# A change to a kernel

A Trainium2 kernel in raw Bass. Each change is traced through the code before it is run; then its result is given, and at the end why.

## The inputs

From the reference program:

~~~python
D_MODEL = 1024
BATCH = 1
SEQ = 1024
DEPTH = 1
CTX_LEN = 256
GRID_W = 64
GDN_HEADS = 4
GDN_DK = 128
GDN_DV = 128
GDN_CONV = 5
GDN_CHUNK = 64
DIFF_HEADS = 4
DIFF_DK = 64
DIFF_DV = 2 * DIFF_DK
Q_BLOCK = 128
ROPE_THETA = 10000.0
D_MIX = GDN_HEADS * GDN_DV + DIFF_HEADS * DIFF_DV
GDN_QK = GDN_HEADS * GDN_DK
GDN_QKV = 2 * GDN_QK + GDN_HEADS * GDN_DV
GDN_Z = GDN_HEADS * GDN_DV
GDN_GATES = 2 * GDN_HEADS
GDN_COLS = GDN_QKV + GDN_Z + 2 * GDN_GATES
DIFF_QK = DIFF_HEADS * 2 * DIFF_DK
DIFF_COLS = 2 * DIFF_QK + DIFF_HEADS * DIFF_DV
IN_COLS = GDN_COLS + DIFF_COLS
MOE_GROUPS = 4
EXPERTS_PER_GROUP = 8
N_EXPERTS = MOE_GROUPS * EXPERTS_PER_GROUP
TOPK_IN_GROUP = 2
D_EXPERT = 512
EXPERT_BLOCK = 128
LN_EPS = 1e-5
NORM_EPS = 1e-6
kernel_name = 'hybrid_gdn_diffattn_hmoe_block'
~~~

The reference program's inputs, by name, type and shape:

~~~text
x: float32 [1, 1024, 1024]
c: float32 [1, 1024]
ctx: float32 [1, 256, 1024]
c_ctx: float32 [1024]
w_ada: float32 [1, 1024, 6144]
b_ada: float32 [1, 6144]
w_in: float32 [1, 1024, 3600]
conv_w: float32 [1, 5, 1536]
gdn_a_log: float32 [1, 2, 4]
gdn_dt_bias: float32 [1, 2, 4]
gdn_norm_w: float32 [1, 128]
diff_lambda: float32 [1, 4, 64]
diff_norm_w: float32 [1, 128]
w_out: float32 [1, 1024, 1024]
ln1_g: float32 [1, 1024]
ln1_b: float32 [1, 1024]
w_router_group: float32 [1, 1024, 4]
b_router_group: float32 [1, 4]
w_router_expert: float32 [1, 1024, 32]
b_router_expert: float32 [1, 32]
w_expert_gate: float32 [1, 32, 1024, 512]
w_expert_up: float32 [1, 32, 1024, 512]
w_expert_down: float32 [1, 32, 512, 1024]
ln2_g: float32 [1, 1024]
ln2_b: float32 [1, 1024]
~~~

## The kernel

This version passes the check below. Parts that the changes do not touch are left out, as marked.

~~~python
import math
from contextlib import ExitStack, contextmanager
import numpy as np
import concourse.bass as bass
from concourse import mybir
F32 = mybir.dt.float32
I32 = mybir.dt.int32
F32R = mybir.dt.float32r
ALU = mybir.AluOpType
ACT = mybir.ActivationFunctionType
AX = mybir.AxisListType.X
P = 128
D = 1024
KD = D // P
SEQ, CTX = 1024, 256
TL, TC = SEQ // P, CTX // P
# ... lines 17 to 19 left out
HD = H * P
DK = 64
NC = 512
CONV = 5
NMOD = 6 * D
NG, NE, EG = 4, 32, 8
DE = 512
SUB = 32
SUBS = P // SUB
QUADS = 2 * SEQ // P + NE // SUBS
BLOCKS = QUADS * SUBS
RANKS = BLOCKS + 4
# ... lines 32 to 37 stand in the diff
HOT = 229312 - 4 * 4 * KD * DE
COLD = HOT - 4 * 2 * KD * DE
ALPHA = 2.0 ** 0.25
LN_EPS, NORM_EPS = 1e-5, 1e-6
# ... lines 42 to 47 left out
G_DECAY, G_NEGC, G_EGC, G_ETOT, G_TAIL = range(GATE_KINDS)
# ... lines 49 to 51 left out
        self.eng, self.sem, self.base, self.n = eng, sem, 0, 0
# ... lines 53 to 67 left out
class Machine:
    def __init__(self, nc, dram):
        self.nc, self.dram = nc, dram
        self.top, self.limit = 16512, 229312
        self.high = 229312 - 4 * (H * TOK + TT * HD + TT * 16)
        self.psum = nc.alloc_psum_tensor("psum", [P, 8 * NC], F32)
        self.keep = {}
    def sb(self, name, shape, dt=F32):
        size = 4 * int(np.prod(shape[1:]))
        t = self.nc.alloc_sbuf_tensor_at(name, shape, dt, offset=self.top)
        self.top += -(-size // 32) * 32
        assert self.top <= self.limit, f"{name} ends at {self.top}"
        return t
    def bank(self, b, n=NC, at=0):
        return self.psum[:, b * NC + at:b * NC + at + n]
    def sem(self, name, lasting=False):
        s = self.nc.alloc_semaphore(name)
        if not lasting:
            self.phase_sems.append(s)
        return s
    def scratch(self, name, shape, dt=F32):
        self.dram[name] = self.nc.dram_tensor(name, shape, dt, kind="Internal").ap()
# ... lines 90 to 92 left out
        last = nc.tensor.matmul(out, a, b, start=(first and n == 0), stop=(final and n == 2))
# ... lines 94 to 100 left out
def layer_norm_stats(nc, dve, link, st, mv, src, plain=False):
    for c in range(2):
        last = nc.vector.bn_stats(st[:, c, :], src[:, c * NC:(c + 1) * NC])
    link(last, plain=plain)
# ... lines 105 to 110 left out
        self.m, self.g, self.bank, self.ring, self.part = m, g, bank, ring, part
# ... lines 112 to 138 left out
                                          m.keep["ident"][at:at + 32, at:at + 2], start=True, stop=True, tile_position=(at, 0))
# ... lines 140 to 149 left out
        here = self.m.keep["modT"][:, scale * KD:(scale + 1) * KD, :]
        return self.m.nc.vector.tensor_scalar(here, here, 1.0, None, ALU.add)
def normed_input(m):
# ... lines 153 to 156 left out
    small = m.sb("small", [P, SMALL])
    m.spare["choice"] = m.top
    csil = m.keep["csil"] = m.sb("csil", [P, KD, 32])
    m.keep.update(mask=mask, modT=modT, ident=mask[:, 0, :], ones=mask[:, 1, :], tri=[mask[:, 2, :], mask[:, 3, :]],
                  before=mask[:, 4, :], neg=[mask[:, 5, :], mask[:, 6, :]])
    m.keep.update(small=small, eps_ln=small[:, 68:69], eps_norm=small[:, 69:70])
    ident = m.keep["ident"]
# ... lines 164 to 181 left out
    st = m.sb("ln_st", [P, 2, 6])
    mv = [m.sb(f"ln_mv{u}", [P, 2]) for u in range(TT)]
    sd = [m.sb(f"ln_sd{u}", [P, 1]) for u in range(TT)]
# ... lines 185 to 188 left out
    stats, std, shifted, normed, turned = (m.sem("x_" + n) for n in ("stats", "std", "shifted", "normed", "turned"))
    low_kept, high_kept, headed, by_act, rested = (m.sem("x_" + n) for n in ("low_kept", "high_kept", "headed", "by_act", "rested"))
    own = m.sem("x_dve_link")
# ... lines 192 to 200 left out
    with nc.Block() as block:
        @block.sync
        def _(sp):
            def load(t):
                sp.dma_start(xt[t][:, :], x[t]).then_inc(loaded[t], 16)
            load(0)
            sp.dma_start(craw[:, :, :], d["c_cols"].rearrange("p (k r) -> p k r", r=2)).then_inc(c_loaded, 16)
            sp.dma_start(small[:, :], d["small"]).then_inc(small_loaded, 16)
            load(1)
            sp.dma_start(mask[:, :, :], d["masks"].rearrange("p (s n) -> p s n", n=P)).then_inc(small_loaded, 16)
            for t in range(2, 7):
                load(t)
            for k in range(KD):
                if k < 3:
                    load(7 + k)
                ada.load(sp, k)
                if k == 3:
                    sp.dma_start(part[:, :], d["b_rows"][:, 0:PIECE]).then_inc(part_loaded, 16)
                    load_head(m, sp, 0)
            load_head(m, sp, 1)
        @block.gpsimd
        def _(pool):
            nc.gpsimd.memset(csil[:, :, :], 0.0).then_inc(c_zeroed, 1)
        @block.scalar
        def _(act):
            def deviation(t):
                act.wait_ge(stats, t + 1)
                nc.scalar.activation(sd[t][:, :], mv[t][:, 1:2], ACT.Sqrt, bias=m.keep["eps_ln"]).then_inc(std, 1)
            def norm(t):
                act.wait_ge(shifted, t + 1)
                nc.scalar.activation(xt[t][:, :], xt[t][:, :], ACT.Identity, scale=sd[t][:, :], bias=nb[t][:, :]).then_inc(normed, 1)
# ... lines 232 to 257 left out
        def _(pe):
            def turn(t):
                pe.wait_ge(normed, t + 1)
                if t >= 3:
                    pe.wait_ge(low_kept, t - 2)
                    pe.wait_ge(high_kept, t - 2)
                for k in range(KD):
                    last = nc.tensor.transpose(turned_x(t, k < LOW_K)[:, k % LOW_K, :], xt[t][:, k * P:(k + 1) * P], ident)
                last.then_inc(turned, 1)
            pe.wait_ge(small_loaded, 32)
            pe.wait_ge(c_ready, 1)
            for t in range(TT):
                turn(t)
                if t >= 4:
                    ada.multiply(pe, t - 4)
            for k in range(TT - 4, KD):
                ada.multiply(pe, k)
            pe.wait_ge(low_kept, TT)
            pe.wait_ge(high_kept, TT)
            ada.turn(pe, range(4), COLS)
            pe.wait_ge(wm_split, 1)
            for k in range(KD):
                pe.wait_ge(rested, k + 1)
                for b in range(2):
                    here = slice(b * NC, (b + 1) * NC)
                    last = split_product(nc, m.bank(b), (wm_head[0][:, k, :], wm_rest[0][:, k, :]),
                                         (hT_head[:, k, here], hT_rest[:, k, here]), k == 0, k == KD - 1)
            last.then_inc(proj, 1)
        @block.vector
        def _(dve):
# ... lines 288 to 292 left out
            def shift(t):
                dve.wait_ge(std, t + 1)
                link(nc.vector.reciprocal(sd[t][:, :], sd[t][:, :]))
                nc.vector.scalar_tensor_tensor(nb[t][:, :], mv[t][:, 0:1], -1.0, sd[t][:, :], ALU.mult, ALU.mult).then_inc(shifted, 1)
# ... lines 297 to 317 left out
            nc.vector.tensor_tensor(wm_rest[0][:, :, :], wm[0][:, :, :], wm_head[0][:, :, :], ALU.subtract).then_inc(wm_split, 1)
# ... lines 319 to 333 left out
    m.top = m.after_hT
# ... lines 335 to 356 left out
def delta_inputs(m):
    nc, d, ident, hT_head, hT_rest = (m.nc, m.dram, m.keep["ident"], m.keep["hT_head"], m.keep["hT_rest"])
# ... lines 359 to 366 left out
    top = m.top
# ... lines 368 to 374 left out
    m.limit = m.wm_at
# ... lines 376 to 383 left out
    sd = m.sb("ssd", [P, TT])
# ... lines 385 to 389 left out
    turned, kept, summed, rooted = m.sem("c_turned"), m.sem("c_kept"), m.sem("c_summed"), m.sem("c_rooted")
    normed, returned, rekept = m.sem("c_normed"), m.sem("c_returned"), m.sem("c_rekept")
    own = m.sem("c_dve_link")
# ... lines 393 to 402 left out
        def _(sp):
            for c in range(1, PARTS):
                if c >= 2:
                    sp.wait_ge(proj, c - 1)
                    load_head(m, sp, c)
                if c in (1, 2):
                    load_tail(m, sp, c - 1)
        @block.gpsimd
        def _(pool):
            for u in range(2):
                for at in (0, gap + SEQ, 2 * gap + TOK):
                    last = nc.gpsimd.memset(padded[u][:, at:at + gap], 0.0)
            last.then_inc(zeroed, 1)
            for c in range(PARTS):
                u, h = c % 2, c % H
                if c >= H:
                    pool.wait_ge(normed if c < QK else kept, c + 1)
                    src = nrm[u] if c < QK else raw[u]
                    dst = d["k" if c < QK else "v"][:, :, h * P:(h + 1) * P].rearrange("t p n -> p t n")
                    pool.dma_start(dst, src[:, :, :]).then_inc(tok_stored[u], 16)
                if c < QK:
                    pool.wait_ge(rekept, groups(c + 1))
                    pool.dma_start(d["qT" if c < H else "kT"][h], back[:, 0:tiles(c) * P]).then_inc(ch_stored, 16)
            for u in range(2):
                pool.wait_ge(tok_stored[u], tok_count(PARTS, u))
            pool.wait_ge(ch_stored, 16 * QK)
# ... lines 429 to 576 left out
    m.top = top
def token_inputs(m):
    nc, d, ident = m.nc, m.dram, m.keep["ident"]
    hT, wt, wt_rest = (m.keep["hT_head"], m.keep["hT_rest"]), m.keep["wt"], m.keep["wt_rest"]
    top, m.limit = m.top, m.high
# ... lines 582 to 603 left out
    g_loaded, g_own, folded, softened, gated, sums, rows_kept, rows_stored_, tailed, exped, exped_e, decayed = (
# ... lines 605 to 612 left out
    read, roped, turned, turned_kept = (m.sem("d_" + n) for n in ("read", "roped", "turned", "turned_kept"))
# ... lines 614 to 625 left out
    own = m.sem("d_dve_link")
    stores = [(Q, t) for t in range(TL)] + [(Z, t) for t in range(TL)]
    def gate(k, r):
# ... lines 629 to 640 left out
    with nc.Block() as block:
# ... lines 642 to 694 left out
        def _(pool):
            for part in ada:
                for k in range(KD):
                    if part is ada[1] and k < 2:
                        pool.wait_ge(ada[0].product, KD - 1 + k)
                    part.load(pool, k)
            for r in range(2):
                ahead.mask_row(pool, r, 0)
# ... lines 703 to 823 left out
        def _(dve):
# ... lines 825 to 834 left out
            def halves(ap):
# ... lines 836 to 867 left out
            def step_gates():
                A, B = range(2)
                g_link = Link(dve, g_own)
                cp, ts = nc.vector.tensor_copy, nc.vector.tensor_scalar
# ... lines 872 to 898 left out
    m.top = top
# ... lines 900 to 931 left out
        row = self.m.dram["gc_rows"][r, s * H:(s + 1) * H, :].rearrange("h n -> (h n)").unsqueeze(0).to_broadcast([P, HD])
        sp.dma_start(self.rowb[r][s % 2][:, :, :].rearrange("p h n -> p (h n)"), row).then_inc(self.row_loaded[r][s % 2], 16)
    def load_k(self, sp, r, s):
        here = slice(self.tile(r, s) * P, (self.tile(r, s) + 1) * P)
# ... lines 936 to 938 left out
        row = self.rowb[r][s % 2][:, :, :]
# ... lines 940 to 947 left out
def delta_rule(m):
    nc, d = m.nc, m.dram
    G, ahead = m.keep["G"], m.keep["ahead"]
    m.top = m.base
    top = m.top
# ... lines 953 to 970 left out
    m.top = m.keep["wt_at"][3]
# ... lines 972 to 977 left out
    zeroed, own = m.sem("e_zeroed"), m.sem("e_dve_link")
# ... lines 979 to 1027 left out
    with nc.Block() as block:
# ... lines 1029 to 1116 left out
        def _(pe):
# ... lines 1118 to 1122 left out
            def blocks(out, places, lhsT, rhs):
                for h in range(H):
                    for i, o in places:
                        last = mm(out[quarter(o), h, :], lhsT(h, i, o), rhs(h, i), start=True, stop=True,
                                  tile_position=(i * B32, o * B32))
# ... lines 1128 to 1181 left out
            def P6(r, s):
                dve_inv.wait(pe, "X5", r, s)
                a, z = half(earlier(r)), half(later(r))
                for h in range(H):
                    last = mm(heads(A(r), B64)[z, h, :], at[r][s % 2][a, h, z], T64[r][a, h, :], start=True, stop=True,
                              tile_position=(a.start, z.start))
                pe_inv.done(last, "P6", r, s)
            def Y6(r, s):
                act_inv.wait(pe, "P6", r, s)
                a, z = half(earlier(r)), half(later(r))
                for h in range(H):
                    last = mm(heads(B(r), B64)[a, h, :], p64[r][z, h, :], TTf[r][s % 2][z, h, z], start=True, stop=True,
                              tile_position=(z.start, a.start))
# ... lines 1195 to 1307 left out
        def _(dve):
            tt, cp, stt = nc.vector.tensor_tensor, nc.vector.tensor_copy, nc.vector.scalar_tensor_tensor
# ... lines 1310 to 1394 left out
    m.top = top
# ... lines 1396 to 1402 left out
        self.v = {n: m.sb("r_" + n, [P, TL]) for n in "gmax tie m1 m2".split()}
        self.desc = {NG: m.keep["small"][:, 0:4], EG: m.keep["small"][:, 4:12]}
        self.own, self.linked = m.sem("r_choice", lasting=True), 0
    def choose(self, dve, a, z):
        nc, n = self.m.nc, z - a
        tt, red = nc.vector.tensor_tensor, nc.vector.tensor_reduce
        here = slice(a, z)
        link = Link(dve, self.own)
        link.base = self.linked
# ... lines 1412 to 1451 left out
        self.own = m.sem("g_mix_link", lasting=True)
        self.joined, self.rooted, self.normed, self.turned, self.kept, self.rested, self.summed = (
            m.sem("g_" + n, lasting=True) for n in ("joined", "rooted", "normed", "turned", "kept", "rested", "summed"))
# ... lines 1455 to 1478 left out
        self.m.nc.scalar.activation(ms, ms, ACT.Sqrt, bias=self.m.keep["eps_norm"], scale=1.0 / P).then_inc(self.rooted, 1)
    def mix(self, dve, t):
        u, tt = t % 2, self.m.nc.vector.tensor_tensor
        link = Link(dve, self.own)
        link.base = self.linked
# ... lines 1484 to 1496 left out
            last = m.nc.tensor.transpose(m.psum[:, k * P:(k + 1) * P], self.Y[t % 2][:, k, :], m.keep["ident"])
# ... lines 1498 to 1511 left out
def attention(m):
    nc, d, ident = m.nc, m.dram, m.keep["ident"]
    dkT, dv = m.keep["dkT"], m.keep["dv"]
    m.top = m.base
# ... lines 1516 to 1519 left out
    m.after = m.top
# ... lines 1521 to 1527 left out
    top = m.top
# ... lines 1529 to 1552 left out
    mixed, summed, tile_kept = m.sem("f_mixed"), m.sem("f_summed"), m.sem("f_tile_kept")
    turned, kept = ([m.sem(f"f_{n}{g}") for g in range(3)] for n in ("turned", "kept"))
    own = m.sem("f_dve_link")
# ... lines 1556 to 1561 left out
    with nc.Block() as block:
        @block.sync
        def _(sp):
            sp.dma_start(lamr[:, :, :], d["rep_lambda"].rearrange("p (a n) -> p a n", n=DK)).then_inc(lam_loaded, 16)
            def load(t):
                sp.wait_ge(scored[0], H * (t - 1))
                sp.wait_ge(scored[1], H * (t - 1))
                sp.dma_start(qT[t % 2][:, :, :], d["dqT"][t].rearrange("p (h n) -> p h n", h=H)).then_inc(q_loaded[t % 2], 16)
            def store(t):
                sp.wait_ge(tile_kept, t + 1)
                sp.dma_start(d["od"][t], ob[t % 2][:, :, :].rearrange("p h n -> p (h n)")).then_inc(stored[t % 2], 16)
            for r in range(2):
                sp.wait_ge(m.keep["o_stored"][r], 16 * TL)
            for dst, src in ((nw[:, :], d["norm_cols"]),
                             (rep_mod[:, :], d["mod_rows"][2:3, :].to_broadcast([P, D])),
                             (w_out[:, :, :], d["w_out"].rearrange("(k p) n -> p k n", p=P))):
                sp.dma_start(dst, src).then_inc(w_loaded, 16)
            for t in range(TL):
                if t + 2 < TL:
                    load(t + 2)
                store(t)
                if 2 <= t < 4:
                    sp.wait_ge(stored[t - 2], 16)
                    outputs.load(sp, t - 2)
            for u in range(2):
                sp.wait_ge(stored[u], 16 * (TL // 2))
        @block.gpsimd
        def _(pool):
            pool.wait_ge(w_loaded, 48)
            nc.gpsimd.tensor_scalar(nw[:, 1:2], nw[:, 1:2], 1.0 - LAM_INIT, None, ALU.mult).then_inc(nw_ready, 1)
            for k in range(KD):
                nc.gpsimd.tensor_tensor(w_out[:, k, :], w_out[:, k, :], rep_mod[:, :], ALU.mult).then_inc(w_scaled, 1)
# ... lines 1594 to 1689 left out
        def _(dve):
# ... lines 1691 to 1722 left out
            def keep_tile(t):
# ... lines 1724 to 1727 left out
                nc.vector.tensor_tensor(ob[u][:, :, :], m.bank(7).rearrange("p (h n) -> p h n", h=H),
                                        r1[u][:, :].unsqueeze(2).to_broadcast([P, H, P]), ALU.mult).then_inc(tile_kept, 1)
            for n in range(-1, HEADS + 2):
# ... lines 1731 to 1743 left out
                if n in REST_AT:
                    k = REST_AT.index(n)
                    dve.wait_ge(w_headed, k + 1)
                    nc.vector.tensor_tensor(w_rest[:, k, :], w_out[:, k, :], w_head[:, k, :], ALU.subtract).then_inc(w_rested, 1)
# ... lines 1748 to 1753 left out
    m.top = top
def mixed_output(m):
    nc, d, ident, modT = m.nc, m.dram, m.keep["ident"], m.keep["modT"]
    raw = m.keep["raw"] = {"hidden": nc.alloc_sbuf_tensor_at("raw_hidden", [P, SLOTS, 2, KD, DE], F32, offset=COLD)}
    lg, w_head, w_rest = (m.keep[n] for n in ("lg", "w_out_head", "w_out_rest"))
    top, m.top, m.limit = m.top, m.high, 229312
    rep_ln = m.sb("rep_ln", [P, 2, D])
    w_route = m.sb("w_route", [P, KD, NG + NE])
    m.top, m.limit = top, m.keep["outputs_at"]
# ... lines 1763 to 1771 left out
    xt, x1, xn = (twice(n, [P, D]) for n in ("xt", "x1", "xn"))
    st = m.sb("g_st", [P, 2, 6])
    mv, sd = ([twice(f"{n}{w}", [P, k]) for w in R2] for n, k in (("mv", 2), ("sd", 1)))
    x_loaded, x1_stored, xn_stored = ([m.sem(f"g_{n}{u}") for u in R2] for n in ("x_loaded", "x1_stored", "xn_stored"))
    projected, taken = m.sem("g_projected"), m.sem("g_taken")
    stats, std = ([m.sem(f"g_{n}{w}") for w in R2] for n in ("stats", "std"))
# ... lines 1778 to 1784 left out
    with nc.Block() as block:
        @block.sync
        def _(sp):
# ... lines 1788 to 1791 left out
            def store_x1(t):
                sp.wait_ge(shaped, t + 1)
                sp.dma_start(d["x1"][t], x1[t % 2][:, :]).then_inc(x1_stored[t % 2], 16)
# ... lines 1795 to 1798 left out
            sp.dma_start(rep_ln[:, :, :], d["rep_ln"].rearrange("p (w n) -> p w n", w=4)[:, 0:2, :]).then_inc(ln_loaded, 16)
# ... lines 1800 to 1817 left out
        def _(act):
            def deviation(w, t):
                act.wait_ge(stats[w], t + 1)
                nc.scalar.activation(sd[w][t % 2][:, :], mv[w][t % 2][:, 1:2], ACT.Sqrt, bias=m.keep["eps_ln"]).then_inc(std[w], 1)
# ... lines 1822 to 1831 left out
            def norm_again(t):
# ... lines 1833 to 1837 left out
                nc.scalar.activation(xn[u][:, :], x1[u][:, :], ACT.Identity, scale=sd[1][u][:, :], bias=nb[u][:, :]).then_inc(x_normed, 1)
# ... lines 1839 to 1841 left out
            def gate(t):
# ... lines 1843 to 1862 left out
        def _(dve):
            link = Link(dve, order)
            tt, stt = nc.vector.tensor_tensor, nc.vector.scalar_tensor_tensor
            def add(t, c):
# ... lines 1867 to 1874 left out
                stt(x1[u][:, here], xt[u][:, here], ALPHA, m.bank(2 + c), ALU.mult, ALU.add).then_inc(taken, 1)
                dve.wait_ge(taken, 2 * t + c + 1)
                link(nc.vector.bn_stats(st[:, c, :], x1[u][:, here]))
            def statistics(t):
                u = t % 2
                nc.vector.bn_aggr(mv[0][u][:, :], st[:, :, :].rearrange("p a b -> p (a b)")).then_inc(stats[0], 1)
            def norm(t):
# ... lines 1882 to 1884 left out
                dve.wait_ge(std[0], t + 1)
                link(nc.vector.reciprocal(sd[0][u][:, :], sd[0][u][:, :]))
                stt(x1[u][:, :], x1[u][:, :], sd[0][u][:, :], rep_ln[:, 1, :], ALU.mult, ALU.add).then_inc(shaped, 1)
# ... lines 1888 to 1890 left out
            def norm_again(t):
                u = t % 2
                dve.wait_ge(std[1], t + 1)
                link(nc.vector.reciprocal(sd[1][u][:, :], sd[1][u][:, :]))
                if t < TL - 1:
                    stt(nb[u][:, :], mv[1][u][:, 0:1], -1.0, sd[1][u][:, :], ALU.mult, ALU.mult).then_inc(shifted, 1)
# ... lines 1897 to 1972 left out
    m.top, m.limit = m.after, HOT
def slot_of(place):
    return (place + 1) % SLOTS
def expert_loader(m, sp, place, u, copied=None):
# ... lines 1977 to 1997 left out
def routing(m, block):
    nc, d, small = m.nc, m.dram, m.keep["small"]
    choice = m.keep["choice"]
    gate = m.keep["gate"] = m.sb("gate", [P, 2, TL])
    row = m.keep["row"] = m.sb("row", [P, 2, TL], I32)
    m.after_rows = m.top
    plan = m.keep["plan"] = m.sb("plan", [P, PLAN], I32)
    ranks = m.keep["ranks"] = m.sb("ranks", [P, RANKS], I32)
# ... lines 2006 to 2011 stand in the diff
    gathered = m.keep["gathered"] = [m.sem(f"i_gathered{u}", lasting=True) for u in range(2)]
    gate_loaded = m.keep["gate_loaded"] = m.sem("r_gate_loaded")
    routed = m.keep["routed"] = m.sem("r_routed")
    raw["down"] = m.sb("raw_down", [P, 2, DE // P, D])
    m.keep["now"] = {"hidden": m.sb("now_hidden", [P, 2, KD, DE]), "down": m.sb("now_down", [P, DE // P, D])}
    top = m.top
# ... lines 2018 to 2020 left out
    v = {n: m.sb("r_" + n, [P, TL]) for n in "gsum e2 den".split()}
    total, x, nblk, some, key, pos, ends, base = (m.sb("r_" + n, [P, NE]) for n in "total x nblk some key pos ends base".split())
    own_col = m.sb("r_own_col", [P, NE])
    key_col, pos_col, nblk_col, used, last_, planf = (m.sb("r_" + n, [P, 1]) for n in "key_col pos_col nblk_col used last planf".split())
    threes, by_three, by_two = (m.sb("r_" + n, [P, 1]) for n in "threes by_three by_two".split())
    some_long, short = (m.sb("r_" + n, [P, NE]) for n in "some_long short".split())
# ... lines 2027 to 2032 left out
    quads = m.sb("r_quads", [P, QUADS])
    rowf = m.sb("r_rowf", [P, 2, TL])
# ... lines 2035 to 2041 stand in the diff
        m.sem("r_" + n) for n in "ordered order_turned planned listed turned picked token_summed token_ready".split())
    lowered = m.sem("r_lowered")
    EXACT = 12582912.0
    @block.sync
    def _(sp):
        for j in range(SUBS):
            here = d["mod_rows"][5:6, j * (D // SUBS):(j + 1) * (D // SUBS)]
            sp.dma_start(rep_g[j * SUB:(j + 1) * SUB, :], here.to_broadcast([SUB, D // SUBS])).then_inc(gate_loaded, 16)
        for w in range(2):
            sp.dma_start(run_mod[:, w, :].rearrange("p (a r) -> p a r", r=RUN),
                         d["mod_rows"][3 + w].rearrange("(a p r) -> p a r", p=P, r=RUN)).then_inc(gate_loaded, 16)
        sp.wait_ge(planned, 1)
        for place in range(2):
            for part in expert_loader(m, sp, place, place):
                part()
    @block.gpsimd
    def _(pool):
        pool.wait_ge(token_ready, 1)
        for u in range(2):
            pool.indirect_dma_start(out=xg[u][:, :], out_offset=None, in_=d["xn2"],
                                    in_offset=bass.IndirectOffsetOnAxis(ap=tok[:, u:u + 1], axis=0)).then_inc(gathered[u], 16)
    @block.vector
    def _(dve):
        link = Link(dve, dve_did)
        tt, ts, red = nc.vector.tensor_tensor, nc.vector.tensor_scalar, nc.vector.tensor_reduce
        stt, cp = nc.vector.scalar_tensor_tensor, nc.vector.tensor_copy
# ... lines 2068 to 2085 left out
        ts(before_key[:, :], key[:, :], key_col[:, :], None, ALU.is_lt).then_inc(keyed, 1)
        tt(v["e2"][:, :], choice.v["m2"][:, :], choice.v["m1"][:, :], ALU.subtract).then_inc(lowered, 1)
# ... lines 2088 to 2107 left out
        ts(before_pos[:, :], pos[:, :], pos_col[:, :], nblk_col[:, :], ALU.is_gt, ALU.mult).then_inc(placed_, 1)
# ... lines 2109 to 2114 left out
        cp(plan[0:1, PLAN_EXPERT:PLAN_EXPERT + NE], m.psum[0:1, 6 * NC:6 * NC + NE]).then_inc(planned, 1)
# ... lines 2116 to 2124 left out
        def each_pick(ap, n):
            return ap.unsqueeze(2).to_broadcast([P, PICKS, n])
# ... lines 2127 to 2130 left out
        for j in range(2):
            here = slice(j * TL, (j + 1) * TL)
            tt(part_hot[:, here, :], is_part[:, here, :], ids[:, :].unsqueeze(2).to_broadcast([P, TL, QUADS]), ALU.mult)
            tt(row_hot[:, here, :], in_part[:, here].unsqueeze(2).to_broadcast([P, TL, P]),
               small[:, COUNT:COUNT + P].unsqueeze(1).to_broadcast([P, TL, P]), ALU.is_equal).then_inc(picked, 1)
# ... lines 2136 to 2139 left out
        link(ts(closed[:, :], closed[:, :], 1.0e6, ids[:, 0:1], ALU.add, ALU.is_le))
        link(red(lists[:, 1:2], closed[:, :], AX, ALU.add))
        link(ts(last_[:, :], used[:, :], -1.0, None, ALU.add))
        ts(lists[:, 1:2], lists[:, 1:2], last_[:, :], None, ALU.min).then_inc(listed, 1)
        link(red(planf[:, :], nblk[:, :], AX, ALU.add))
        cp(plan[:, PLAN_BLOCKS:], planf[:, :])
        link(ts(planf[:, :], planf[:, :], 1.0 / SUBS, None, ALU.mult))
        link(tt(quads[:, :], planf[:, :].to_broadcast([P, QUADS]), small[:, COUNT:COUNT + QUADS], ALU.is_gt))
        link(red(planf[:, :], quads[:, :], AX, ALU.add))
        cp(plan[:, PLAN_QUADS:PLAN_QUADS + 1], planf[:, :])
        cp(plan[:, PLAN_EXPERTS:PLAN_EXPERTS + 1], used[:, :])
        dve.wait_ge(token_summed, 1)
# ... lines 2152 to 2163 stand in the diff
            last = nc.scalar.activation(sums_of[:, n, :], m.keep[part], ACT.Copy)
        last.then_inc(rounded, 1)
        act.wait_ge(chosen, 1)
        nc.scalar.activation(eg[:, :, :], eg[:, :, :], ACT.Exp).then_inc(act_did, 1)
        act.wait_ge(lowered, 1)
        nc.scalar.activation(v["e2"][:, :], v["e2"][:, :], ACT.Exp).then_inc(act_did, 1)
    @block.tensor
    def _(pe):
        ones, before = sums_of[:, 0, :], sums_of[:, 1, :]
        every = choice.M[:, :, :].rearrange("p t e -> p (t e)")
        pe.wait_ge(rounded, 1)
        pe.wait_ge(chosen, 1)
        nc.tensor.matmul(m.bank(1, TL * NE), ones, every, start=True, stop=True).then_inc(counted, 1)
        nc.tensor.matmul(m.bank(0, TL * NE), before, every, start=True, stop=True)
        pe.wait_ge(keyed, 1)
        nc.tensor.matmul(m.bank(3, NE), ones[0:NE, :], before_key[0:NE, :], start=True, stop=True).then_inc(sorted_, 1)
        pe.wait_ge(placed_, 1)
        nc.tensor.matmul(m.bank(4, NE), ones[0:NE, :], before_pos[0:NE, :], start=True, stop=True).then_inc(based, 1)
        pe.wait_ge(ordered, 1)
        nc.tensor.matmul(m.psum[0:1, 6 * NC:6 * NC + P], lists[:, 0:1], m.keep["ident"], start=True, stop=True).then_inc(order_turned, 1)
        for n in range(PICKS):
            if n % TL == 0:
                pe.wait_ge(picked, n // TL + 1)
            last = nc.tensor.matmul(m.bank(2, QUADS), row_hot[:, n, :], part_hot[:, n, :], start=(n == 0), stop=(n == PICKS - 1))
# ... lines 2188 to 2193 stand in the diff
        routing(m, block)
        experts(m, block)
def experts(m, block):
    nc, d, ident, modT, plan, ranks, tok = (m.nc, m.dram, *(m.keep[n] for n in ("ident", "modT", "plan", "ranks", "tok")))
    raw, loads = m.keep["raw"], m.keep["raw_loaded"]
    top = m.top
    m.scratch("yb", [QUADS * P, D])
    x1 = m.keep["x1"] = [nc.alloc_sbuf_tensor_at(f"j_x1{t}", [P, D], F32, offset=COLD + 4 * D * t) for t in range(TL)]
    rep_ln = m.keep["late_ln"] = nc.alloc_sbuf_tensor_at("j_rep_ln", [P, 2, D], F32, offset=COLD + 4 * D * TL)
    early = m.keep["early"] = m.sem("j_early", lasting=True)
    WIDE = D // SUBS
    U2 = range(2)
    now = m.keep["now"]
    xg, gathered = m.keep["xg"], m.keep["gathered"]
    yo = [m.sb(f"i_y{u}", [P, SUBS, WIDE]) for u in U2]
    assert m.top <= COLD
    m.top, m.limit = m.spare["masks"]
    hs = m.sb("i_silu", [P, P])
    hh = [m.sb(f"i_h{u}", [P, P]) for u in U2]
    hT = [m.sb(f"i_hT{u}", [P, P]) for u in U2]
# ... lines 2214 to 2219 stand in the diff
    used = {n: m.sem(f"i_{n}_used") for n in now}
    all_stored = m.sem("i_all_stored")
    nothing_ready, nothing_stored = m.sem("i_nothing_ready"), m.sem("i_nothing_stored")
# ... lines 2223 to 2225 left out
    silued, mixed, h_turned, y_kept = (m.sem("i_" + n) for n in ("silued", "mixed", "h_turned", "y_kept"))
    ybt = d["yb"].rearrange("(q s p) (j n) -> q j p s n", s=SUBS, p=SUB, j=SUBS)
    ybq = d["yb"].rearrange("(q p) n -> q p n", p=P)
# ... lines 2229 to 2260 left out
    def by_blocks(ap):
        return ap.rearrange("p (w b x) -> p w b x", w=2, x=SUB)
    def columns_of(ap, j):
        return ap.rearrange("p w (b j x) -> p j w b x", j=SUBS, x=SUB)[:, j]
    def hidden_bank(s):
        return m.bank(2 + s % 2, 2 * P)
    def down_bank(s):
        return m.bank(5 + s % 2, WIDE)
    @block.sync
    def _(sp):
        sp.wait_ge(routed, 1)
        experts_ = sp.value_load(plan[0:1, PLAN_EXPERTS:PLAN_EXPERTS + 1], min_val=2, max_val=NE)
        nq = sp.value_load(plan[0:1, PLAN_QUADS:PLAN_QUADS + 1], min_val=LOW, max_val=QUADS)
        def follow(place, u):
            for part in expert_loader(m, sp, place, u, copied if u > 1 else None):
                part()
        AHEAD = 2 * SLOTS
        with sp.If(2 < experts_):
            follow(2, 2)
        with sp.Fori(0, (NE - 3 + AHEAD - 1) // AHEAD) as i:
            for u in range(3, 3 + AHEAD):
                with sp.If(AHEAD * i + u < experts_):
                    follow(AHEAD * i + u, u)
        sp.wait_ge(copied["hidden"], experts_ * KD)
        for t in range(TL):
            sp.dma_start(x1[t][:, :], d["x1"][t]).then_inc(early, 16)
        sp.dma_start(rep_ln[:, :, :], d["rep_ln"].rearrange("p (w n) -> p w n", w=4)[:, 2:4, :]).then_inc(early, 16)
        sp.wait_ge(nothing_ready, 1)
        with sp.Fori(0, QUADS - LOW) as j:
            with sp.If(nq < j + LOW + 1):
                sp.dma_start(flat(one(ybq, j + LOW)).rearrange("p (k n) -> p k n", k=KD), nothing[:, :].unsqueeze(1).to_broadcast([P, KD, D // KD])).then_inc(nothing_stored, 16)
            with sp.If(j + LOW < nq):
                sp.sem_inc(nothing_stored, 16)
        sp.wait_ge(nothing_stored, 16 * (QUADS - LOW))
        sp.sem_inc(all_stored, 1)
    @block.gpsimd
    def _(pool):
        def gather(q, i, u):
            pool.wait_ge(x_turned[u], i)
            pool.indirect_dma_start(out=xg[u][:, :], out_offset=None, in_=d["xn2"],
                                    in_offset=bass.IndirectOffsetOnAxis(ap=tok[:, q:q + 1], axis=0)).then_inc(gathered[u], 16)
        pool.wait_ge(routed, 1)
        nc.gpsimd.memset(nothing[:, :], 0.0).then_inc(nothing_ready, 1)
        blocks(pool, start=lambda q, i, u: gather(q + 2, i + 1, u))
    @block.tensor
    def _(pe):
        def turn_x(i, u):
            pe.wait_ge(gathered[u], 16 * i + 16)
# ... lines 2309 to 2312 left out
        def hidden(b, u, s, place, ks):
            pe.wait_ge(copied["hidden"], place * KD + ks[-1] + 1)
            for k in ks:
                for j in range(SUBS):
                    last = nc.tensor.matmul(by_blocks(hidden_bank(s)[j * SUB:(j + 1) * SUB, :]), xm[u][:, k, s * SUB:(s + 1) * SUB],
                                            columns_of(now["hidden"][:, :, k, :], j), start=(k == 0), stop=(k == KD - 1),
                                            tile_position=(0, j * SUB))
                last.then_inc(used["hidden"], 1)
        def down(b, s, place):
            pe.wait_ge(h_turned, b + 1)
            if b >= 1:
                pe.wait_ge(y_kept, b - 1)
            pe.wait_ge(copied["down"], place * KE + KE)
            for k in range(KE):
                for j in range(SUBS):
                    last = nc.tensor.matmul(down_bank(s)[j * SUB:(j + 1) * SUB, :], hT[s % 2][:, k * SUB:(k + 1) * SUB],
                                            now["down"][:, k, j * WIDE:(j + 1) * WIDE], start=(k == 0), stop=(k == KE - 1),
                                            tile_position=(0, j * SUB))
# ... lines 2331 to 2356 left out
    def _(act):
# ... lines 2358 to 2367 left out
        def gate(b, s):
# ... lines 2369 to 2376 left out
        def body(q, i, u, s):
# ... lines 2378 to 2387 left out
            if q >= LOW or s == SUBS - 1:
                act.wait_ge(y_kept, b + 1)
        def store(q, i, u):
            for j in range(SUBS):
                act.dma_start(ybt[q, j], yo[u][j * SUB:(j + 1) * SUB, :, :]).then_inc(stored[u], 16)
# ... lines 2393 to 2402 left out
        act.wait_ge(stored[0], ((nq + 1) >> 1) * (16 * SUBS))
        act.wait_ge(stored[1], (nq >> 1) * (16 * SUBS))
        act.sem_inc(all_stored, 1)
    @block.vector
    def _(dve):
        def copy_hidden(at, counts, b):
            for first in range(SLOTS):
                dve.wait_ge(loads["hidden"][slot_of(first)], counts[first])
            loaded = raw["hidden"][:, bass.ds(at, 1), :, :, :].rearrange("p a w k n -> p (a w) k n")
# ... lines 2412 to 2416 left out
            counts = [nc.vector.snap((third(place + SLOTS - first) + (1 if first else 0)) * 32) for first in range(SLOTS)]
            return place, nc.vector.snap(hidden_slot(place)), counts
        def keep_y(b, i, u, s):
# ... lines 2420 to 2426 stand in the diff
            dve.wait_ge(mixed, b + 1)
            if b >= 2:
                dve.wait_ge(used["down"], (b - 1) * KE)
            nc.vector.transpose(hT[s % 2][:, :], hh[s % 2][:, :]).then_inc(h_turned, 1)
        def body(q, i, u, s):
            b = q * SUBS + s
# ... lines 2433 to 2438 left out
            mix(b + 1, (s + 1) % SUBS)
            keep_y(b, i, u, s)
        dve.wait_ge(routed, 1)
        dve.wait_ge(gate_loaded, 16 * (SUBS + 2))
# ... lines 2443 to 2446 left out
        for k in range(KD):
            nc.vector.tensor_copy(now["hidden"][:, :, k, :], raw["hidden"][:, slot_of(0), :, k, :]).then_inc(copied["hidden"], 1)
        here, (after, at, counts) = place_of(dve, 0), look(1)
# ... lines 2450 to 2477 stand in the diff
            by_dve = 0
            for t in range(TL):
                for here in pieces(t):
                    if t in BY_POOL:
                        sp.wait_ge(pool_ready, BY_POOL.index(t) + 1)
                    else:
                        by_dve += 1
                        sp.wait_ge(dve_ready, by_dve)
                    sp.dma_start(out[t][:, here], acc[t][:, here]).then_inc(stored[t], 16)
            for t in range(TL):
# ... lines 2488 to 2535 stand in the diff
                if t not in BY_POOL:
                    dve.wait_ge(inverted, t + 1)
                    dve.wait_ge(centred, t + 1)
                    for here in pieces(t):
                        stt(acc[t][:, here], acc[t][:, here], sd[t][:, :], rep_ln[:, 1, here], ALU.mult, ALU.add).then_inc(dve_ready, 1)
            for t in range(TL):
                measure(t)
                centre(t)
                shape(t)
        @block.scalar
# ... lines 2546 to 2552 stand in the diff
                nc.scalar.activation(acc[t][:, :], acc[t][:, :], ACT.Identity, scale=sd[t][:, :]).then_inc(scaled, 1)
            for t in range(TL):
                deviation(t)
                if t in BY_POOL:
                    scale(t)
def program(nc, dram):
    m = Machine(nc, dram)
# ... lines 2560 to 2567 left out
def constants():
    i = np.arange(P)
    row, col = i[:, None], i[None, :]
    parts = [row == col, np.ones((P, P)), row <= col, row >= col, row < col,
             -BIG * (row > col), -BIG * (row < col)]
    masks = np.concatenate([np.asarray(x, np.float32) for x in parts], axis=1)
# ... lines 2574 to 2577 left out
    rope = np.concatenate([f(a) for f in (np.cos, np.sin) for a in ang for _ in range(2)], axis=1).astype(np.float32)
    small = np.zeros((P, SMALL), np.float32)
    small[:, COUNT:COUNT + P] = np.arange(P)
    small[:, 0:4] = [4, 3, 2, 1]
    small[:, 4:12] = [8, 7, 6, 5, 4, 3, 2, 1]
    small[:, 12:20] = np.arange(8) * P
# ... lines 2584 to 2589 stand in the diff
    for r in range(2):
        for lv in range(LEVELS32):
            b = 1 << lv
            a, z = (row, col) if r == 0 else (col, row)
            parts.append((a // (2 * b) == z // (2 * b)) & (a // b % 2 == 0) & (z // b % 2 == 1))
    parts += [(i[:, None] // 32 % 2 == b) & (col >= 0) for b in range(2)]
    compact = np.concatenate([np.asarray(x, np.float32) for x in parts], axis=1)
    return {"compact": compact, "masks": masks, "rope": rope, "small": small, "ids": ids}
def kernel(x, c, ctx, c_ctx, w_ada, b_ada, w_in, conv_w, gdn_a_log, gdn_dt_bias, gdn_norm_w,
# ... lines 2599 to 2623 left out
    dram = {}
    for name, a in arrays.items():
        a = arrays[name] = np.ascontiguousarray(a)
        dram[name] = nc.dram_tensor("in_" + name, a.shape, mybir.dt.from_np(a.dtype), kind="ExternalInput").ap()
    dram["out"] = nc.dram_tensor("out", (SEQ, D), F32, kind="ExternalOutput").ap()
# ... lines 2629 to 2631 left out
~~~

## The check

Each version is built for the chip and then run in the instruction-level simulator with its race detector on. The run must end, and the outputs must be finite and agree with the reference within bounds. A version can fail by a data race, a semaphore race, a deadlock, NaN or inf, wrong values, a read of memory that it has not written, or a refusal by the build. The simulator fills memory that was never written with NaN and refuses most reads of bytes that still belong to an earlier tile.

## Change 1, to the kernel above

~~~diff
--- before.py
+++ after.py
@@ -32,6 +32,7 @@
 PLAN_EXPERT, PLAN_QUADS, PLAN_EXPERTS, PLAN_BLOCKS = 0, NE, NE + 1, NE + 2
 PLAN = PLAN_BLOCKS + 1
 COUNT = 96
+LATE_EPS = 71
 SMALL = COUNT + P
 SLOTS = 3
 RUN = 8
@@ -2006,6 +2007,7 @@
     tok = m.keep["tok"] = m.sb("tok", [P, QUADS + 2], I32)
     raw = m.keep["raw"]
     m.keep["raw_loaded"] = {n: [m.sem(f"w_{n}_loaded{u}", lasting=True) for u in range(k)] for n, k in (("hidden", SLOTS), ("down", 2))}
+    gate_turned = m.keep["gate_turned"] = m.sem("r_gate_turned")
     rep_g = m.keep["rep_g"] = m.sb("rep_g", [P, D // SUBS])
     run_mod = m.keep["run_mod"] = m.sb("run_mod", [P, 2, KD])
     xg = m.keep["xg"] = [m.sb(f"i_x{u}", [P, D]) for u in range(2)]
@@ -2035,7 +2037,11 @@
     PICKS = 2 * TL
     part_of, in_part = m.sb("r_part_of", [P, PICKS]), m.sb("r_in_part", [P, PICKS])
     part_hot, row_hot = m.sb("r_part_hot", [P, PICKS, QUADS], F32R), m.sb("r_row_hot", [P, PICKS, P], F32R)
+    row_one = nc.alloc_sbuf_tensor_at("r_row_one", [P, PICKS, P], F32, offset=m.top - 4 * PICKS * P)
     is_part = m.sb("r_is_part", [P, PICKS, QUADS])
+    part_gate = m.sb("r_part_gate", [P, PICKS, QUADS])
+    gate_quads = m.sb("r_gate_quads", [P, QUADS])
+    gated, gate_summed, gate_kept = (m.sem("r_" + n) for n in ("gated", "gate_summed", "gate_kept"))
     dve_did, act_did, rounded, counted, chosen, keyed, sorted_, placed_, based = (
         m.sem("r_" + n) for n in "dve act rounded counted chosen keyed sorted placed based".split())
     ordered, order_turned, planned, listed, turned, picked, token_summed, token_ready = (
@@ -2152,12 +2158,16 @@
         cp(tok[:, 0:QUADS], m.bank(2, QUADS)).then_inc(token_ready, 1)
         dve.wait_ge(act_did, 2)
         link(red(v["gsum"][:, :], eg[:, :, :], AX, ALU.add))
-        link(ts(v["den"][:, :], v["e2"][:, :], 1.0, None, ALU.add))
+        link(ts(v["den"][:, :], v["e2"][:, :], 1.0, ALPHA, ALU.add, ALU.mult))
         link(tt(v["den"][:, :], v["den"][:, :], v["gsum"][:, :], ALU.mult))
         link(nc.vector.reciprocal(gate[:, 0, :], v["den"][:, :]))
         link(tt(gate[:, 1, :], gate[:, 0, :], v["e2"][:, :], ALU.mult))
         dve.wait_ge(turned, 1)
         cp(ranks[0:1, :], m.psum[0:1, 5 * NC:5 * NC + RANKS]).then_inc(routed, 1)
+        flat_gate = gate[:, :, :].rearrange("p j t -> p (j t)")
+        tt(part_gate[:, :, :], is_part[:, :, :], each_pick(flat_gate, QUADS), ALU.mult).then_inc(gated, 1)
+        dve.wait_ge(gate_summed, 1)
+        cp(gate_quads[:, :], m.bank(7, QUADS)).then_inc(gate_kept, 1)
     @block.scalar
     def _(act):
         for n, part in enumerate(("ones", "before")):
@@ -2188,6 +2198,16 @@
         last.then_inc(token_summed, 1)
         pe.wait_ge(listed, 1)
         nc.tensor.matmul(m.psum[0:1, 5 * NC:5 * NC + P], lists[:, 1:2], m.keep["ident"], start=True, stop=True).then_inc(turned, 1)
+        pe.wait_ge(gated, 1)
+        for n in range(PICKS):
+            last = nc.tensor.matmul(m.bank(7, QUADS), row_one[:, n, :], part_gate[:, n, :], start=(n == 0), stop=(n == PICKS - 1))
+        last.then_inc(gate_summed, 1)
+        pe.wait_ge(gate_kept, 1)
+        for s in range(SUBS):
+            for j in range(SUBS):
+                last = nc.tensor.matmul(m.bank(7, QUADS, P + s * QUADS)[j * SUB:(j + 1) * SUB, :], m.keep["ident"][:, s * SUB:(s + 1) * SUB],
+                                        gate_quads[:, :], start=True, stop=True, tile_position=(0, j * SUB))
+        last.then_inc(gate_turned, 1)
     m.top = top
 def routed_experts(m):
     with m.nc.Block() as block:
@@ -2214,6 +2234,7 @@
     nothing = m.sb("i_nothing", [P, D // KD])
     m.top, m.limit = m.spare["choice"]
     xm = [m.sb(f"i_xm{u}", [P, KD, P]) for u in U2]
+    gate_col, gate_turned, gate_ready = m.sb("i_gate_col", [P, BLOCKS]), m.keep["gate_turned"], m.sem("i_gate_ready")
     rep_g, run_mod, mod_ready = m.keep["rep_g"], m.keep["run_mod"], m.sem("i_mod_ready")
     routed, gate_loaded, first_kept = m.keep["routed"], m.keep["gate_loaded"], m.sem("i_first_kept")
     copied = {n: m.sem(f"i_{n}_copied") for n in now}
@@ -2420,7 +2441,7 @@
             dve.wait_ge(used["down"], b * KE + KE)
             if s == 0:
                 dve.wait_ge(stored[u], 16 * SUBS * i)
-            nc.vector.tensor_tensor(yo[u][:, s, :], down_bank(s), rep_g[:, :], ALU.mult).then_inc(y_kept, 1)
+            nc.vector.scalar_tensor_tensor(yo[u][:, s, :], down_bank(s), gate_col[:, b:b + 1], rep_g[:, :], ALU.mult, ALU.mult).then_inc(y_kept, 1)
         def mix(b, s):
             dve.wait_ge(silued, b + 1)
             nc.vector.tensor_tensor(hh[s % 2][:, :], hs[:, :], hidden_bank(s)[:, P:2 * P], ALU.mult).then_inc(mixed, 1)
@@ -2450,28 +2471,28 @@
         with dve.If(here < after):
             copy_hidden(at, counts, 0)
         ahead = [after, look(2)]
+        dve.wait_ge(gate_turned, 1)
+        nc.vector.tensor_copy(gate_col[:, :].rearrange("p (q s) -> p s q", s=SUBS),
+                              m.bank(7, BLOCKS, P).rearrange("p (s q) -> p s q", s=SUBS)).then_inc(gate_ready, 1)
         mix(0, 0)
+        dve.wait_ge(gate_ready, 1)
         blocks(dve, block=body)
     m.top = top
 def combine(m):
-    nc, d, gate, row, ident = m.nc, m.dram, m.keep["gate"], m.keep["row"], m.keep["ident"]
-    x1, rep_ln, early = m.keep["x1"], m.keep["late_ln"], m.keep["early"]
+    nc, d, row = m.nc, m.dram, m.keep["row"]
+    acc, rep_ln, early = m.keep["x1"], m.keep["late_ln"], m.keep["early"]
+    late_eps = m.keep["small"][:, LATE_EPS:LATE_EPS + 1]
     m.top, m.limit = m.after_rows, COLD
-    y1, y2, acc = ([m.sb(f"j_{n}{t}", [P, D]) for t in range(TL)] for n in ("y1", "y2", "acc"))
-    m.top, m.limit = COLD + 4 * D * (TL + 2), 229312
-    by_gate, by_alpha = m.sb("j_by_gate", [P, 2, TL, P]), m.sb("j_by_alpha", [P, P])
     st = m.sb("j_st", [P, 2, 6])
     mv, sd = ([m.sb(f"j_{n}{t}", [P, k]) for t in range(TL)] for n, k in (("mv", 2), ("sd", 1)))
     gathered, stored = ([m.sem(f"j_{n}{t}") for t in range(TL)] for n in ("gathered", "stored"))
-    diagonal, summed, std, own = (m.sem("j_" + n) for n in ("diagonal", "summed", "std", "dve_link"))
+    std, own = m.sem("j_std"), m.sem("j_dve_link")
     stats, centred, inverted, scaled, dve_ready, pool_ready = (m.sem("j_" + n) for n in ("stats", "centred", "inverted", "scaled", "dve_ready", "pool_ready"))
     out = d["out"].rearrange("(t p) n -> t p n", p=P)
-    HELD = 4
+    LEAD = 3
     BY_POOL = (2, 3, 4, 5, 6)
     def pieces(t):
         return [slice(0, D)] if t < TL - 1 else [slice(0, NC), slice(NC, D)]
-    def sums(t):
-        return m.psum[:, 2 * (t % HELD) * NC:2 * (t % HELD) * NC + D]
     with nc.Block() as block:
         @block.sync
         def _(sp):
@@ -2488,48 +2509,35 @@
                 sp.wait_ge(stored[t], 16 * len(pieces(t)))
         @block.gpsimd
         def _(pool):
-            for t in range(TL):
-                for j, y in enumerate((y1, y2)):
-                    pool.indirect_dma_start(out=y[t][:, :], out_offset=None, in_=d["yb"],
-                                            in_offset=bass.IndirectOffsetOnAxis(ap=row[:, j, t:t + 1], axis=0)).then_inc(gathered[t], 16)
+            def add_pick(t, j):
+                if j:
+                    pool.wait_ge(gathered[t], 16)
+                pool.indirect_dma_start(out=acc[t][:, :], out_offset=None, in_=d["yb"],
+                                        in_offset=bass.IndirectOffsetOnAxis(ap=row[:, j, t:t + 1], axis=0),
+                                        compute_op=ALU.add).then_inc(gathered[t], 16)
+            pool.wait_ge(early, 16 * (TL + 1))
+            for t in range(TL + LEAD - 1):
+                if t < TL:
+                    add_pick(t, 0)
+                if t >= LEAD - 1:
+                    add_pick(t - LEAD + 1, 1)
             for t in BY_POOL:
                 pool.wait_ge(scaled, BY_POOL.index(t) + 1)
                 nc.gpsimd.tensor_tensor(acc[t][:, :], acc[t][:, :], rep_ln[:, 1, :], ALU.add).then_inc(pool_ready, 1)
-        @block.tensor
-        def _(pe):
-            halves = [slice(c * NC, (c + 1) * NC) for c in range(2)]
-            pe.wait_ge(diagonal, 1)
-            pe.wait_ge(early, 16 * (TL + 1))
-            def residual(t):
-                for here in halves:
-                    nc.tensor.matmul(sums(t)[:, here], by_alpha[:, :], x1[t][:, here], start=True, stop=False)
-            for t in range(HELD):
-                residual(t)
-            for t in range(TL):
-                if t >= HELD:
-                    pe.wait_ge(centred, t - HELD + 1)
-                    residual(t)
-                pe.wait_ge(gathered[t], 32)
-                for here in halves:
-                    nc.tensor.matmul(sums(t)[:, here], by_gate[:, 0, t, :], y1[t][:, here], start=False, stop=False)
-                    nc.tensor.matmul(sums(t)[:, here], by_gate[:, 1, t, :], y2[t][:, here], start=False, stop=True).then_inc(summed, 1)
         @block.vector
         def _(dve):
             link = Link(dve, own)
-            tt, stt = nc.vector.tensor_tensor, nc.vector.scalar_tensor_tensor
-            nc.vector.tensor_scalar(by_alpha[:, :], ident, ALPHA, None, ALU.mult)
-            tt(by_gate[:, :, :, :].rearrange("p j t n -> p (j t) n"), ident.unsqueeze(1).to_broadcast([P, 2 * TL, P]),
-               gate[:, :, :].rearrange("p j t -> p (j t)").unsqueeze(2).to_broadcast([P, 2 * TL, P]), ALU.mult).then_inc(diagonal, 1)
+            stt = nc.vector.scalar_tensor_tensor
             dve.wait_ge(early, 16 * (TL + 1))
             def measure(t):
+                dve.wait_ge(gathered[t], 32)
                 for c in range(2):
-                    dve.wait_ge(summed, 2 * t + c + 1)
-                    last = nc.vector.bn_stats(st[:, c, :], sums(t)[:, c * NC:(c + 1) * NC])
+                    last = nc.vector.bn_stats(st[:, c, :], acc[t][:, c * NC:(c + 1) * NC])
                 link(last)
                 nc.vector.bn_aggr(mv[t][:, :], st[:, :, :].rearrange("p a b -> p (a b)")).then_inc(stats, 1)
             def centre(t):
                 dve.wait_ge(stats, t + 1)
-                stt(acc[t][:, :], sums(t), mv[t][:, 0:1], rep_ln[:, 0, :], ALU.subtract, ALU.mult).then_inc(centred, 1)
+                stt(acc[t][:, :], acc[t][:, :], mv[t][:, 0:1], rep_ln[:, 0, :], ALU.subtract, ALU.mult).then_inc(centred, 1)
             def shape(t):
                 dve.wait_ge(std, t + 1)
                 nc.vector.reciprocal(sd[t][:, :], sd[t][:, :]).then_inc(inverted, 1)
@@ -2546,7 +2554,7 @@
         def _(act):
             def deviation(t):
                 act.wait_ge(stats, t + 1)
-                nc.scalar.activation(sd[t][:, :], mv[t][:, 1:2], ACT.Sqrt, bias=m.keep["eps_ln"]).then_inc(std, 1)
+                nc.scalar.activation(sd[t][:, :], mv[t][:, 1:2], ACT.Sqrt, bias=late_eps).then_inc(std, 1)
             def scale(t):
                 act.wait_ge(inverted, t + 1)
                 act.wait_ge(centred, t + 1)
@@ -2584,6 +2592,7 @@
     small[:, 20:68] = np.arange(48)
     small[:, 68] = LN_EPS
     small[:, 69] = NORM_EPS
+    small[:, LATE_EPS] = LN_EPS / ALPHA ** 2
     ids = (np.arange(P)[:, None] + P * np.arange(TL)[None, :]).astype(np.float32)
     row, col = i[:, None] % 32, np.arange(32)[None, :]
     parts = [row == col]
~~~

### Trace

1. Hunks in order.
 - `LATE_EPS = 71`: a column of `small`, below `COUNT = 96`.
 - `routing` gains a semaphore `gate_turned`.
 - `routing` scratch gains `row_one` (a fixed-offset alias), `part_gate` [P,16,24], `gate_quads` [P,24] and semaphores `gated`, `gate_summed`, `gate_kept`.
 - DVE in `routing`: `den` is scaled by ALPHA. After the `routed` increment come a product into `part_gate` and a copy of bank 7 into `gate_quads`.
 - PE in `routing`: 16 matmuls into bank 7 columns 0..23, then 16 tiled ones into columns 128..223.
 - `experts`: `gate_col` [P,96] in the choice region, semaphore `gate_ready`, `keep_y` multiplies by a gate column, and DVE copies bank 7 to `gate_col`.
 - `combine`: y1, y2, diagonals and the PE block are removed. Accumulating gathers go into `acc` = `x1`, and `late_eps` is the bias.
 - `constants`: column 71 is filled.

2. Constants. QUADS = 16 + 8 = 24, BLOCKS = 96, PICKS = 16. `small[:, 71]` lies between 69 and 96. It is written on the host before the array is loaded, and no printed line uses 71 otherwise. Arithmetic: gates are divided by ALPHA, so x1 + Σ(g/ALPHA)·y is the old sum over ALPHA. Its variance is divided by ALPHA², and eps `LN_EPS / ALPHA ** 2` matches. The normalised result is unchanged.

3. Alias `row_one`. Its offset is `m.top - 4 * PICKS * P`, evaluated right after `row_hot` was allocated. `row_hot` takes 4·16·128 = 8192 bytes, a multiple of 32, so both start at the same byte. Its 0/1 values are written by the `is_equal` instruction, which increments `picked`. PE waited for `picked` before its first use, so PE also has the order here.

4. The gate matmuls. `row_one[:, n, :]` (fp32, 128×128) with `part_gate[:, n, :]` (128×24) gives [P,24] in bank 7, start on n = 0 and stop on n = 15. Each placed row receives its pick's gate. Then output [32,24] at partitions 32j takes `ident[:, 32s:32s+32]`, K = 128, tile position (0, 32j), which matches the output's start partition. Columns run from 128 to 128 + 95 = 223, inside 512. Each is a single start/stop product, so clearing the bank's bits harms no open sum.

5. Could the new waits form a cycle? DVE: `gated` → wait `gate_summed` → `gate_kept`. PE: wait `gated` → `gate_summed` → wait `gate_kept` → `gate_turned`. DVE reaches `dve.wait_ge(gate_turned, 1)` after copies for places 0 and possibly 1. PE needs nothing from `experts` before `gate_turned`. No cycle.

6. `gate_col` is written with `gate_ready`, and DVE waits for it before `blocks`. The layout "p (q s)" gives column 4q + s = b, as `gate_col[:, b:b + 1]` reads. The `keep_y` instruction has one PSUM tensor input and one SBUF tensor input plus a [P,1] scalar, which is legal for VectorE. Who else uses bank 7 in `experts`? Hidden uses 2 and 3, down uses 5 and 6; `turn_x`'s lines are left out.

7. Lifetime of the new scratch. Formerly the last printed DVE action of `routing` was the `ranks` copy with `.then_inc(routed, 1)`. PE's `turned` matmul came before it, so `routed` meant that routing scratch was dead. Now `part_gate` is written, and `row_one`, `part_gate` and `gate_quads` are read, after `routed`. Which engine reuses those bytes after `routed`?

8. SP in `experts`: `sp.wait_ge(routed, 1)`, then `with sp.If(2 < experts_): follow(2, 2)`. `slot_of(2)` = 3 % 3 = 0, so hidden weights go to slot 0 of `raw_hidden`. HOT = 229312 − 65536 = 163776 and COLD = 163776 − 32768 = 131008. Slot 0 is therefore bytes 131008..163776. `mixed_output` ends with `m.limit = HOT`, so routing scratch may extend through exactly that slot.

9. Does it? Lower bound for `top` in `routing`: start 16512, masks 3584, `small` 896, and the choice region, which must hold `xm` (8192) and `gate_col` (384), give 29568. The persistent routing tensors follow: `raw_down` 32768, `now_hidden` 32768, `now_down` 16384, `xg` 8192, and `rep_g`, `run_mod`, `ranks`, `plan`, `tok`, `gate`, `row` about 1900. That gives about 121500. Upper bound: `yo` takes 8192 from the same `top` and `assert m.top <= COLD` holds, so `top` ≤ 122816. The two bounds agree closely.

10. Scratch from about 121500: the printed small tensors before `part_hot` take about 2.1 KiB, giving 123600. `part_hot` 1536 gives 125100, `row_hot` 8192 gives 133300, `is_part` 1536 gives 134900, `part_gate` 1536 gives 136400, and `gate_quads` follows. Left-out tensors such as `sums_of`, `closed` and `before_key` push these up only. `row_one`'s tail, `is_part`, `part_gate` and `gate_quads` thus lie above 131008, in slot 0. Lines 2018 to 2020 are left out and could move `m.top`, but the limit HOT makes sense only for scratch that enters slot 0.

11. Is there some other order between SP's load and these reads? The loader receives `copied` for u > 1, and its body is left out. If it has no wait for a first use of slot 0, the DMA follows `routed` directly and races with DVE's write of `part_gate` and PE's 16 matmuls. If it waits for `copied["hidden"]` of place 0, those increments follow DVE's `gate_summed` wait, so `part_gate` and `row_one` are safe. `gate_quads` is not: PE reads it in the 16 tiled matmuls after `gate_kept`. DVE issues the place 0 copies before `dve.wait_ge(gate_turned, 1)`, so their `copied` increments say nothing about PE's reads. Neither form of wait closes it. SP never waits for `gate_turned`.

12. `yo` at `top`..`top` + 8192 also overlaps the start of the `routing` scratch. The first `keep_y` comes after DVE's `gate_turned` wait, so that overlap is ordered. The Pool memset of `nothing` lies in the masks spare, whose four kinds of tensor total 3072 = 6·512, matching the masks other than `ident`; the new reads use only `ident` from there.

13. `combine`. Indirect accumulate issued from GpSimd is the legal path. The Trainium skill (DMA: Bandwidth & Descriptors) warns that an accumulating DMA beside another access of the same bytes loses writes unless the earlier semaphore is waited for. Here pick 0 follows `pool.wait_ge(early, 16 * (TL + 1))`, and pick 1 follows `pool.wait_ge(gathered[t], 16)`, when only pick 0 has been issued. For t = 0..7 the trips are 0..9, and trip 9 adds pick 1 of tile 7. DVE waits for 32. `centre` in place follows `stats`, so bn_stats has finished. The PE block's waits left with it, and `summed` and `diagonal` have no remaining waiter.

14. Weighing. Arithmetic, bank columns, cycle freedom and `combine` hold. The fault met first is the early `routed`: SP's DMA of place 2 into slot 0 is not ordered against the gate reads in scratch at about 136 KB. Nothing printed orders it on any schedule where more than two experts are used. The forecast is a data race in SBUF; the remaining doubt is in the left-out allocation lines and loader.

Verdict before the run: it fails with a data race (chance of passing: 20 in 100).

### Result

The version read memory that it had not written, or went out of bounds.

~~~text
RuntimeError: Attempt to read data for sbuf tensor r_row_one_14991 (id: 315) accessed memory that's potentially conflicting with
  - r_row_hot_14990 (line 78, 
~~~

## Trying a fix

The message, which is cut after "line 78,", refuses a read through `r_row_one` because its bytes conflict with `r_row_hot`. The added `row_one = nc.alloc_sbuf_tensor_at(...)` starts on `row_hot`'s 8192 bytes. Only the `is_equal` in the `for j in range(2)` loop fills them, through `row_hot`; PE then reads `row_one[:, n, :]`, which no line writes. A repair can write the fp32 rows through `row_one` before `gated`. After `token_summed`, PE has finished with `row_hot`, so DVE can rewrite the same bytes without more space. Other printed overlays, such as `raw_hidden` and `j_x1`, are written through their own names. Steps 7 to 11 name a second fault: SP goes from `routed` to place 2 while gate scratch is live. SP therefore also needs `gate_turned`.

~~~diff
--- before.py
+++ after.py
@@ -2166,4 +2166,6 @@
         cp(ranks[0:1, :], m.psum[0:1, 5 * NC:5 * NC + RANKS]).then_inc(routed, 1)
         flat_gate = gate[:, :, :].rearrange("p j t -> p (j t)")
+        tt(row_one[:, :, :], each_pick(in_part[:, :], P),
+           small[:, COUNT:COUNT + P].unsqueeze(1).to_broadcast([P, PICKS, P]), ALU.is_equal)
         tt(part_gate[:, :, :], is_part[:, :, :], each_pick(flat_gate, QUADS), ALU.mult).then_inc(gated, 1)
         dve.wait_ge(gate_summed, 1)
@@ -2291,4 +2293,5 @@
     def _(sp):
         sp.wait_ge(routed, 1)
+        sp.wait_ge(gate_turned, 1)
         experts_ = sp.value_load(plan[0:1, PLAN_EXPERTS:PLAN_EXPERTS + 1], min_val=2, max_val=NE)
         nq = sp.value_load(plan[0:1, PLAN_QUADS:PLAN_QUADS + 1], min_val=LOW, max_val=QUADS)
~~~

DVE rewrites the bytes after `token_summed`, and `gated` on its next instruction publishes both operands, the pattern `picked` already uses. `gate_turned` follows `gate_kept` and all PE gate reads, so SP's load of slot 0 comes after them. DVE and PE reach it with places 0 and 1 only, which SP loads earlier, so no cycle forms. Remaining risks are whether the checker accepts the overlaid write, left-out scratch readers, and the untested tiled matmuls and accumulating gathers. Passing is more likely than not. Chance of passing: 72 in 100.

The patched version passed the check.

The run confirms that both hunks together pass; it proves neither alone, and the patched version was not run on a chip. The wait on `gate_turned` orders the loads of place 2. The rewrite stores the same 0/1 values again through `row_one`, an extra DVE pass. For the refused read it only quiets the check, since PE reads the same values from the same bytes as before. The try's remark that `raw_hidden` is written through its own name rests on the loader's body, which is left out. SP gives up the overlap of those loads with the gate sums. Allocating `row_one` with `m.sb` would avoid the overlay, if its 8192 bytes fit below HOT.

## Why change 1 failed

The rule that decides the case is the check's own: most reads of bytes that still belong to an earlier tile are refused, whatever they hold. Before the change these bytes were read only under the name of their writer.

Apart from the race of steps 7 to 11, the refused read itself would do no harm on a chip: same address, 4-byte elements of 0 and 1, and PE had already waited for both `picked` increments. The overlay was not run on a chip.

The trace in hindsight. Step 3 went wrong. It found that "both start at the same byte" and closed on "PE also has the order here". It assumed that order and equal bytes suffice, and did not ask whether anything is written under the name `row_one`.

Step 14 then ranked the race of steps 7 to 11 first, a separate fault. Recounted, `top` is at least 121600 against an upper bound of 122816, so `gate_quads` does fall in slot 0, above 131008, if the scratch starts at `top`. The patched version orders SP's loads of place 2 behind `gate_turned`. That the race would have been reported was not run. If it is real, it would harm a chip too, since the DMA could overwrite gate data before PE reads it.

To carry over. When a change lays a second tensor over live bytes and reads them through it, check that the bytes were written under the name that reads them, separately from address and order.
